# A change to a kernel

A Trainium2 kernel in raw Bass. Each change is traced through the code before it is run; then its result is given, and at the end why.

## The inputs

From the reference program:

~~~python
D_MODEL = 1024
BATCH = 1
SEQ = 512
DEPTH = 1
CHUNK = 64
N_HEADS = D_MODEL // 128
HEAD_DIM = 64
ATT_W = N_HEADS * HEAD_DIM
Q_BLOCK = 128
CONV_C = D_MODEL // 2
CONV_K = 31
PEER_HEADS = 8
PEER_DK = 128
PEER_DHALF = PEER_DK // 2
N_KEYS = 128
N_EXPERTS = N_KEYS * N_KEYS
PEER_TOPK = 16
PEER_BLOCK = 128
ALPHA = (2.0 * DEPTH) ** 0.25
BETA = (8.0 * DEPTH) ** -0.25
LN_EPS = 1e-5
SPLIT_SIZES = (ATT_W, ATT_W, ATT_W, N_HEADS, CONV_C, CONV_C, D_MODEL, D_MODEL)
IN_WIDTH = int(sum(SPLIT_SIZES))
kernel_name = "hybrid_fox_conformer_peer_block"
_drawn_inputs = setup_inputs
def setup_inputs(seed: int = 0) -> dict:
    key = jax.random.key(seed)
    ks = jax.random.split(key, 24)
    f32 = jnp.float32
    nrm = lambda k, shp: jax.random.normal(k, shp, f32)
    L, D = DEPTH, D_MODEL
    return {
        "x": nrm(ks[0], (BATCH, SEQ, D)),
        "c": nrm(ks[1], (BATCH, D)),
        "w_mod": nrm(ks[2], (L, D, 6 * D)) * (0.5 * D ** -0.5),
        "b_mod": nrm(ks[3], (L, 6 * D)) * 0.02,
        "w_in": nrm(ks[4], (L, D, IN_WIDTH)) * D ** -0.5,
        "b_f": jax.random.uniform(ks[5], (L, N_HEADS), f32, 1.0, 5.0),
        "conv_w": nrm(ks[6], (L, CONV_K, CONV_C)) * CONV_K ** -0.5,
        "conv_b": nrm(ks[7], (L, CONV_C)) * 0.02,
        "conv_ln_g": 1.0 + 0.02 * nrm(ks[8], (L, CONV_C)),
        "conv_ln_b": 0.02 * nrm(ks[9], (L, CONV_C)),
        "w_attn_out": nrm(ks[10], (L, ATT_W, D)) * (ATT_W ** -0.5 * BETA),
        "w_conv_out": nrm(ks[11], (L, CONV_C, D)) * (CONV_C ** -0.5 * BETA),
        "w_out": nrm(ks[12], (L, D, D)) * (D ** -0.5 * BETA),
        "ln1_g": 1.0 + 0.02 * nrm(ks[13], (L, D)),
        "ln1_b": 0.02 * nrm(ks[14], (L, D)),
        "peer_wq": nrm(ks[15], (L, D, PEER_HEADS * PEER_DK)) * D ** -0.5,
        "peer_sub_keys": nrm(ks[16], (L, 2, N_KEYS, PEER_DHALF)) * PEER_DHALF ** -0.5,
        "peer_u": nrm(ks[17], (L, N_EXPERTS, D)) * D ** -0.5,
        "peer_v": nrm(ks[18], (L, N_EXPERTS, D)) * BETA,
        "ln2_g": 1.0 + 0.02 * nrm(ks[19], (L, D)),
        "ln2_b": 0.02 * nrm(ks[20], (L, D)),
    }
def setup_inputs(seed=0):
    import zlib
    import numpy as np
    out = dict(_drawn_inputs(seed))
    spreads = {}
    factors = {'conv_b': 3.061, 'conv_ln_g': 3.967, 'conv_ln_b': 4.261, 'ln2_g': 2.835, 'ln2_b': 2.949}
    for name, (base, spread) in spreads.items():
        noise = np.random.default_rng([zlib.crc32(name.encode()), seed]).standard_normal(out[name].shape)
        drawn = base * np.exp(spread * noise) if base else spread * noise
        out[name] = __import__('jax').numpy.asarray(drawn.astype(out[name].dtype))
    for name, factor in factors.items():
        out[name] = (out[name] * factor).astype(out[name].dtype)
    return out
~~~

## The kernel

This version passes the check below. Parts that the changes do not touch are left out, as marked.

~~~python
from contextlib import ExitStack
import concourse.bass as bass
from concourse import mybir
F32 = mybir.dt.float32
F32R = mybir.dt.float32r
I32 = mybir.dt.int32
U32 = mybir.dt.uint32
ALU = mybir.AluOpType
ACT = mybir.ActivationFunctionType
AX = mybir.AxisListType.X
P = 128
D = 1024
T = 512
KD = D // P
TT = T // P
# ... lines 16 to 19 left out
CC = 512
CT = CC // P
TAPS = 31
PH = 8
NK = 128
TOPK = 16
# ... lines 26 to 29 left out
HALF = D // 2
Q0, K0, F0, V0, C0, G0 = 0, 4, 8, 9, 13, 21
Y0, O0, W0, NBLK = 37, 45, 53, 61
RAW = 4
SPL = 3
STREAM = [("mod", 0), ("mod", 8), ("mod", 1), ("mod", 9), ("w", 0), ("mod", 2), ("w", 1), ("mod", 10), ("w", 2)]
# ... lines 36 to 41 left out
AT_STREAM = {e: s for s, e in enumerate(STREAM)}
# ... lines 43 to 46 left out
TD = TT - 1
TN = TD * P
TB = 32
NTB = TN // TB
TOK = 4
WIDE = 8
NBT = P // TOK
NG = CH // GR
# ... lines 55 to 75 stand in the diff
        base = (nc.sbuf_base + 31) // 32 * 32
        def sb(name, shape, dt, kb):
            return nc.alloc_sbuf_tensor_at(name, shape, dt, offset=base + int(kb * KB))
        def sem(name):
            return ctx.enter_context(nc.semaphore(name))
        bank = [ctx.enter_context(nc.psum_tensor(f"bank{i}", [P, 512], F32)) for i in range(8)]
        act_hi = sb("act_hi", [P, KD, T], F32R, 0)
        act_lo = sb("act_lo", [P, KD, T], F32R, 16)
# ... lines 84 to 113 left out
        x2s = sb("x2s", [P, D], F32, 100)
        sc2 = sb("sc2", [P, 2 * PH, NK], F32, 112)
# ... lines 116 to 122 stand in the diff
        wf = sb("wf", [P, 2, TN], F32, 84)
        vhi = sb("vhi", [P, VR, HALF], F32R, 104)
        vlo = sb("vlo", [P, VR, HALF], F32R, 112)
        eh = sb("eh", [P, GR, TN], F32R, 120)
        el = sb("el", [P, GR, TN], F32R, 132)
        vraw = sb("vraw", [P, VR, HALF], F32, 144)
# ... lines 129 to 140 left out
        def small(name, shape, dt):
            n = 4
            for s in shape[1:]:
                n *= s
            t = nc.alloc_sbuf_tensor_at(name, shape, dt, offset=base + cur[0])
            cur[0] += (n + 31) // 32 * 32
            return t
        ident = small("ident", [P, P], F32)
        iota = small("iota", [P, NK], F32)
# ... lines 150 to 152 left out
        convw = small("convw", [P, CT, TAPS], F32)
        convv = small("convv", [P, 3, CT], F32)
        bf = small("bf", [HEADS, 1], F32)
        stats = small("stats", [P, TT, 2, 6], F32)
        mv = small("mv", [P, TT, 2], F32)
        sq = small("sq", [P, 4, TT], F32)
        att_s = small("att_s", [P, 4, TT], F32)
        idxN = small("idxN", [P, SLOTS], I32)
# ... lines 161 to 166 stand in the diff
        sv = sb("sv", [P, PH, 2, TOPK], F32, 105)
        si = sb("si", [P, PH, 2, TOPK], U32, 106)
        sif = sb("sif", [P, PH, 2, TOPK], F32, 107)
        cv = sb("cv", [P, PH, TOPK], F32, 108)
        pos = sb("pos", [P, PH, TOPK], U32, 108.5)
        posf = sb("posf", [P, PH, TOPK], F32, 109)
        sel = sb("sel", [P, 2, PH, TOPK], F32, 109.5)
        gsum = sb("gsum", [P, 2, PH], F32, 110.5)
        selI = sb("selI", [P, 2, P], I32, 111)
# ... lines 176 to 182 stand in the diff
        x_in = [sem(f"x_in{t}") for t in range(TT)]
        c_in = sem("c_in")
# ... lines 185 to 226 left out
        conv_mm = sem("conv_mm")
# ... lines 228 to 246 left out
        sc_mm = sem("sc_mm")
        sc_read = sem("sc_read")
        gate_sub = sem("gate_sub")
        gate_exp = sem("gate_exp")
        sel_r = sem("sel_r")
        eq_r = sem("eq_r")
        eqm_r = sem("eqm_r")
        xs_mm = sem("xs_mm")
        xs_r = sem("xs_r")
# ... lines 256 to 261 stand in the diff
        gel_out = [sem(f"gel_out{i}") for i in range(2)]
        back_in = [sem(f"back_in{i}") for i in range(3)]
        ug_in = [sem(f"ug_in{i}") for i in range(RING)]
# ... lines 265 to 269 left out
        vg_in = [sem(f"vg_in{i}") for i in range(RING)]
# ... lines 271 to 293 left out
            def link(self, ins):
                self.n += 1
                ins.then_inc(self.s, 1)
                self.eng.wait_ge(self.s, self.n)
        def need(eng, s, value):
            if value > 0:
                eng.wait_ge(s, value)
# ... lines 301 to 327 left out
                else:
                    pe.wait_ge(z_act, by_act.index(m) + 1)
# ... lines 330 to 338 stand in the diff
        block = ctx.enter_context(nc.Block())
        @block.sync
        def _(sp):
            sp.dma_start(cs[:], cb.broadcast_to([P, D])).then_inc(c_in, 16)
            for s in range(RAW):
                sp.dma_start(raw[:, s, :], w_modt[STREAM[s][1]]).then_inc(raw_in[s], 16)
                sp.dma_start(xres[:, s, :], x[s * P:(s + 1) * P, :]).then_inc(x_in[s], 16)
            for dst, src in ((bmod[:], b_modc), (bf[:], b_fc), (convw[:], conv_wc), (convv[:], conv_vec)):
                sp.dma_start(dst, src).then_inc(small_in, 16)
            def stream(s):
                kind, n = STREAM[s]
                if s >= RAW:
                    sp.wait_ge(raw_free, s - RAW + 1)
                sp.dma_start(raw[:, s % RAW, :], w_modt[n] if kind == "mod" else wblk[n]).then_inc(raw_in[s % RAW], 16)
            s_f = AT_STREAM[("w", C0 + 2)]
            for s in range(RAW, s_f):
                stream(s)
            sp.wait_ge(f_ready, 1)
# ... lines 357 to 364 stand in the diff
                             keys_t[side]).then_inc(small_in, 16)
            def load_u(c):
                vector, pool_own = low_before(c - RAW + 1)
                need(sp, u_lo, vector)
                need(sp, u_lo_pool, pool_own)
                sp.dma_start(raw[:, c % RAW, :], u_t[c]).then_inc(u_in[c % RAW], 16)
            def load_v(g, k, half):
                n, c = half * GR + k, chunk(GR * g + k)
                need(sp, v_lo, 16 * g + n - VR + 1)
                src = v_half[c, half]
                sp.dma_start(vraw[:, n % VR, :], src).then_inc(v_in[n % VR], 16)
            sp.wait_ge(raw_free, len(STREAM))
            def store_gel(m):
                sp.wait_ge(gel_r, 4 * m + 4)
                sp.dma_start(gel_dram[m], gelz[:, m % 2 * 4:m % 2 * 4 + 4, :]).then_inc(gel_out[m % 2], 16)
# ... lines 380 to 383 left out
            def load_g(q):
                need(sp, w_mul, 4 * q - 4)
                c = chunk(4 * q)
                sp.dma_start(gring[:, q % 2], gates_dram[:, :, c:c + 4, :].rearrange("b p i t -> p b i t")
                             ).then_inc(g_in[q % 2], 16)
            def load_back(pr):
                m = chunk(2 * pr) // 4
                sp.wait_ge(u_mm, CH)
                sp.wait_ge(w_mul, 2 * pr - 4)
                sp.wait_ge(gel_out[m % 2], 16 * (m // 2 + 1))
# ... lines 394 to 400 stand in the diff
                load_v(0, k, 0)
            for c in range(PRE, PRE + RAW):
# ... lines 403 to 422 left out
            for g in range(NG):
                if g == ROW_GROUP:
                    sp.wait_ge(x1_out, 16)
                    sp.dma_start(xfin[:, 0:TD, :], x1_dram[1:TT].rearrange("t p d -> p t d")).then_inc(x1_in, 16)
                    sp.dma_start(xfin[:, TD, :], x1_dram[0]).then_inc(x1_in, 16)
                    for i in range(2):
                        sp.dma_start(rows2[:, 1 + i, :], rows[2 + i:3 + i].broadcast_to([P, D])).then_inc(fin_in, 16)
# ... lines 430 to 434 left out
            for i, t in enumerate((TD, 0, 1)):
                sp.wait_ge(y_p, i + 1)
                r = (t + 1) % TT * P
                sp.dma_start(out[r:r + P, :], xfin[:, t, :]).then_inc(y_out, 16)
            for half in range(2):
                sp.wait_ge(y_r, half + 1)
                cut = slice(half * HALF, (half + 1) * HALF)
                sp.dma_start(out[TD * P:TT * P, cut], xfin[:, TD - 1, cut]).then_inc(y_out, 16)
            sp.wait_ge(y_out, 16 * (TT + 1))
        @block.gpsimd
        def _(pool):
            ch = Chain(pool, pch)
            ch.link(nc.gpsimd.memset(ident[:], 0.0))
            ch.link(nc.gpsimd.affine_select(out=ident[:], in_=ident[:], compare_op=ALU.not_equal, fill=1.0,
# ... lines 449 to 454 stand in the diff
            nc.gpsimd.memset(ka[DH:DH + 2, :, :], 1.0).then_inc(const_r, 1)
            pool.wait_ge(const_r, 1)
            pool.wait_ge(xa_r, 2)
            ch.link(nc.gpsimd.memset(mask[:], 0.0))
            nc.gpsimd.affine_select(out=mask[:], in_=mask[:], compare_op=ALU.is_ge, fill=NEG,
                                    base=T - P, pattern=[[-1, T]], channel_multiplier=1).then_inc(mask_r, 1)
# ... lines 461 to 466 left out
            for k in range(1, TAPS):
                ch.link(nc.gpsimd.tensor_scalar(ptmp[:], hc[:, i, k:k + T], convw[:, i, k:k + 1], None, ALU.mult))
                ch.link(nc.gpsimd.tensor_tensor(conv[:, i, :], conv[:, i, :], ptmp[:], ALU.add))
# ... lines 470 to 472 left out
                pool.dma_start(xres[:, t, :], x[t * P:(t + 1) * P, :]).then_inc(x_again, 16)
            for i in range(2):
# ... lines 475 to 480 stand in the diff
            pool.wait_ge(row_in, 32)
            for i, t in enumerate((3, 2)):
                pool.wait_ge(xa_r, 3 + i)
                gain_bias(xres, outg, rows1, t).then_inc(x1_p, 1)
            pool.wait_ge(x1_p, 2)
            pool.wait_ge(x1_r, 2)
# ... lines 487 to 493 stand in the diff
                    in_offset=bass.IndirectOffsetOnAxis(ap=idxN[:, j:j + 1], axis=0)).then_inc(ug_in[j % RING], 16)
            def low_u(c):
# ... lines 496 to 512 stand in the diff
                    pool.wait_ge(dot_r, SLOTS - RING + n + 1)
                else:
                    pool.wait_ge(quad_mm, (n - RING) // 4 + 1)
                pool.indirect_dma_start(
                    out=ring[:, n % RING, :], out_offset=None, in_=v_tab,
                    in_offset=bass.IndirectOffsetOnAxis(ap=idxT[:, tok:tok + 1], axis=0)).then_inc(vg_in[n % RING], 16)
            pool.wait_ge(fin_in, 32)
            for i, t in enumerate((TD, 0, 1)):
                pool.wait_ge(xa_r, 6 + i + 1)
                nc.gpsimd.tensor_tensor(xfin[:, t, :], acc[:, t, :], rows2[:, 2, :], ALU.add).then_inc(y_p, 1)
        @block.scalar
        def _(act):
# ... lines 525 to 656 left out
            for n in range(W0, NBLK):
# ... lines 658 to 661 left out
                if n == W0:
                    act.wait_ge(xs_mm, 1)
                    for half in range(2):
                        nc.scalar.activation(x2s[:, half * HALF:(half + 1) * HALF], bank[2 + half][:, :],
                                             ACT.Copy).then_inc(xs_r, 1)
# ... lines 667 to 670 left out
            def gelu(c):
                m = c // 4
                act.wait_ge(u_mm, c + 1)
                if c >= PRE:
                    act.wait_ge(w_mul, c - PRE + 1)
# ... lines 676 to 678 left out
            def ahead(c):
                if c:
# ... lines 681 to 690 stand in the diff
                nc.scalar.activation(stage[:, s, :, t0:t0 + TOK].rearrange("p i t -> p t i"),
                                     bank[2 + b % 2][:, :].rearrange("p (t i) -> p t i", t=TOK),
# ... lines 693 to 721 stand in the diff
            def part_v(g, n, last=False):
                act.wait_ge(v_in[n % VR], 16 * (4 * g + n // VR + 1))
                before = v_before(n, last)
                if before is not None:
                    need(act, v_mm, 16 * g + before + 1)
                hi_slot, _ = v_slot(n, last)
                nc.scalar.activation(hi_slot, vraw[:, n % VR, :], ACT.Copy).then_inc(v_hi, 1)
            for j in range(FILL):
# ... lines 730 to 736 stand in the diff
                    part_v(0, j - 5)
            gelu(PRE - 1)
            def group(g, last=False):
                for k in range(GR):
                    if k == 0:
                        part_w(GR * g + GR - 1, GR - 1)
                    c = PRE + GR * g + k
# ... lines 744 to 752 left out
                if g == W_GROUP:
                    act.wait_ge(dot_r, SLOTS)
# ... lines 755 to 774 left out
        def _(dve):
# ... lines 776 to 781 left out
            def entry():
                s = done[0]
                kind, n = STREAM[s]
# ... lines 785 to 797 left out
            def scales(last, roots, between=lambda: None, shift=True, ts=slice(0, TT), meanwhile=None):
# ... lines 799 to 803 left out
                nc.vector.tensor_scalar(sq[:, 0, ts], mv[:, ts, 1], EPS, None, ALU.add).then_inc(var_r, 1)
# ... lines 805 to 846 left out
            for kd in range(KD + 1):
                if kd < KD:
# ... lines 849 to 851 left out
                    both = modc[:, kd:kd + 9:8]
                    nc.vector.tensor_tensor(both, both, bmod[:, kd:kd + 9:8], ALU.add).then_inc(mod_r, 1)
# ... lines 854 to 856 left out
            for n in range(G0):
                if n > 1:
                    until(n + 2)
                if n == F0:
                    dve.wait_ge(blk_mm, n + 1)
                    nc.vector.tensor_scalar(frow[:, 2, :], bank[z_bank[n]][0:HEADS, :], bf[:, 0:1], None,
                                            ALU.add).then_inc(f_log, 1)
# ... lines 864 to 949 left out
            dve.wait_ge(conv_mm, 1)
# ... lines 951 to 954 left out
            dve.wait_ge(conv_mm, 2)
            nc.vector.tensor_scalar(rbc[:, 0, :], bank[5][:, :], EPS, None, ALU.add).then_inc(conv_v, 1)
# ... lines 957 to 974 left out
            for j in range(4):
# ... lines 976 to 978 left out
                for r in range(2):
                    nc.vector.tensor_tensor(ga[:, 2 * j + r, :], ga[:, 2 * j + r, :], gb[:, 2 * j + r, :],
                                            ALU.add).then_inc(m_raw, 1)
                for r in range(2):
                    m = 2 * j + r
                    dve.wait_ge(a_hi, KD + m + 1)
# ... lines 985 to 997 left out
            def gate_bank(t, half):
# ... lines 999 to 1001 left out
                else:
                    dve.wait_ge(blk_mm, O0 + 4 * half + 4)
# ... lines 1004 to 1053 left out
            def low_u(c):
                if on_pool(c):
                    return
                dve.wait_ge(u_hi, c + 1)
                nc.vector.tensor_tensor(wlo[:, c % SPL, :], raw[:, c % RAW, :],
                                        whi[:, c % SPL, :].bitcast(F32), ALU.subtract).then_inc(u_lo, 1)
            def dot(j):
                dve.wait_ge(ug_in[j % RING], 16 * (j // RING + 1))
                nc.vector.scalar_tensor_tensor(out=ring[:, j % RING, :], in0=ring[:, j % RING, :], scalar=1.0,
                                               in1=x2s[:], op0=ALU.mult, op1=ALU.mult,
                                               accum_out=own_a[:, j:j + 1]).then_inc(dot_r, 1)
            dots = iter(range(SLOTS))
            def best(lists, top, idx, spare, between, free=None):
# ... lines 1067 to 1105 stand in the diff
                        shape = [P, PH, na, nb]
                        last = nc.vector.tensor_tensor(
                            dst[:, :, off:off + na * nb].rearrange("p h (a b) -> p h a b", b=nb),
                            src[:, :, 0, a:a + na].unsqueeze(3).broadcast_to(shape),
# ... lines 1110 to 1121 stand in the diff
                                        ALU.subtract).then_inc(gate_sub, 1)
                def compare(h):
                    shape = [P, TOPK, NCAND]
                    nc.vector.tensor_tensor(eq[:, h % 2], posf[:, h, :].unsqueeze(2).broadcast_to(shape),
# ... lines 1126 to 1132 stand in the diff
                compare(0)
# ... lines 1134 to 1160 stand in the diff
                link(nc.vector.tensor_copy(selI[:, 0, :], bank[2][:, 0:P]))
                link(nc.vector.tensor_scalar(selI[:, 1, :], selI[:, 0, :], NK - 1, None, ALU.bitwise_and))
                link(nc.vector.tensor_scalar(selI[:, 0, :], selI[:, 0, :], NK.bit_length() - 1, None,
# ... lines 1164 to 1174 stand in the diff
                                             ALU.is_equal))
                nc.vector.tensor_tensor(row[:, 0], selT[:, 1, part].unsqueeze(2).broadcast_to(shape), keys_of,
# ... lines 1177 to 1205 stand in the diff
                if g < BESIDE:
                    dve.wait_ge(gel_r, c + 1)
                    src = gelz[:, c % PS, :]
                else:
                    dve.wait_ge(back_in[pr % 3], 16 * ((pr - BESIDE * GR // 2) // 3 + 1))
                    src = gback[:, pr % 3, c % 2, :]
# ... lines 1212 to 1226 left out
            def wait_sum(g, half, t):
                if t < TD - 1 or (g == NG - 1 and half == 1):
                    dve.wait_ge(pv_mm, 2 * (TD - 1) * g + (TD - 1) * half + t + 1)
                else:
                    dve.wait_ge(v_mm, 16 * g + GR * half + GR)
            def add(g, half, first):
                for t in range(TD):
# ... lines 1234 to 1236 left out
                    src = pv_bank(g, half, t)[:, :]
                    if first:
                        nc.vector.tensor_copy(dst, src).then_inc(pv_add, 1)
                    else:
                        nc.vector.tensor_tensor(dst, dst, src, ALU.add).then_inc(pv_add, 1)
            def residual(t, half):
                cut = slice(half * HALF, (half + 1) * HALF)
                dve.wait_ge(pv_add, 2 * TD * (NG - 2))
# ... lines 1245 to 1252 left out
            def gated_sum(g, t, half):
                cut = slice(half * HALF, (half + 1) * HALF)
                dve.wait_ge(pv_add, 2 * TD * g + TD * half + t + 1)
# ... lines 1256 to 1271 left out
            def group(g, first=False, last=False):
# ... lines 1273 to 1310 left out
                for k in range(GR):
# ... lines 1312 to 1319 left out
                    if g == W_GROUP and k == 1:
                        dve.wait_ge(own_gel, 1)
                        nc.vector.tensor_tensor(own_a[:], own_a[:], own_g[:], ALU.mult).then_inc(own_w, 1)
# ... lines 1323 to 1330 left out
                    if g == W_GROUP and k > 5:
                        for i in (2 * k - 12, 2 * k - 11):
                            part = slice(i * QUAD, (i + 1) * QUAD)
                            nc.vector.tensor_tensor(wz[:, part, :],
                                                    wT[:, part].unsqueeze(2).broadcast_to([P, QUAD, QUAD]),
                                                    eye[:], ALU.mult).then_inc(wz_r, 1)
                if last:
                    for t in range(TD):
# ... lines 1339 to 1349 stand in the diff
                if j >= 5:
                    low_v(0, j - 5)
# ... lines 1352 to 1360 left out
            for half in range(2):
                finished(xfin, acc, rows2, TD - 1, slice(half * HALF, (half + 1) * HALF)).then_inc(y_r, 1)
        @block.tensor
        def _(pe):
# ... lines 1365 to 1384 left out
            def low_ready(n):
                pe.wait_ge(raw_free, AT_STREAM[("w", n)] + 1)
# ... lines 1387 to 1488 left out
            last.then_inc(conv_mm, 1)
# ... lines 1490 to 1494 left out
            last.then_inc(conv_mm, 1)
# ... lines 1496 to 1508 left out
            for half in range(2):
                for b in range(4):
                    if half == 0:
                        pe.wait_ge(a_lo, KD + 2 * b + 2)
# ... lines 1513 to 1523 left out
            pe.wait_ge(u_raw, 2 * KD)
# ... lines 1525 to 1532 left out
            def first_product(c, kds=range(KD)):
                if kds[0] == 0:
                    if on_pool(c):
                        pe.wait_ge(u_lo_pool, low_before(c + 1)[1])
                    else:
                        pe.wait_ge(u_lo, low_before(c + 1)[0])
                    need(pe, gel_r, c - 1)
                for kd in kds:
                    w = slice(kd * P, (kd + 1) * P)
                    last = three(bank[c % 2][:, 0:TN], whi[:, c % SPL, w], wlo[:, c % SPL, w],
# ... lines 1543 to 1600 stand in the diff
                pe.wait_ge(w_lo, GR * g + k + 1)
                for t in range(TD):
                    if k == 0:
                        need(pe, pv_add, 2 * TD * (g - 1) + TD * half + t + 1)
# ... lines 1605 to 1610 left out
            def quad(i):
                if i == 0:
                    pe.wait_ge(wz_r, 4)
                    pe.wait_ge(pv_add, 2 * TD * V_GROUP)
                for j in range(4):
                    n = 4 * i + j
                    pe.wait_ge(vg_in[n % RING], 16 * (n // RING + 1))
# ... lines 1618 to 1623 left out
            def beside(g, half, k):
                r = g - V_GROUP
                four = 0 <= r < 2
                first = 4 * r if r < 2 else 8 + 3 * (r - 2)
                if 0 <= r and (k in (3, 7) if half == 0 or four else k == 4):
                    i = first + 2 * half + (k == 7)
                    if i < QUAD:
                        quad(i)
            def group(g, last=False):
                for k in range(GR):
# ... lines 1634 to 1636 left out
                    if g == ROW_GROUP and k == 2:
                        pe.wait_ge(pv_add, 2 * TD * g)
# ... lines 1639 to 1642 left out
                if not last:
                    for k in range(GR):
                        second_product(g, k, 1)
                        if g == W_GROUP and k == 3:
                            pe.wait_ge(own_w, 1)
                            pe.wait_ge(gel_r, CH)
                            nc.tensor.transpose(bank[0][:, 0:P], own_a[:], ident[:]).then_inc(wT_mm, 1)
# ... lines 1650 to 1653 left out
            for t in range(TD):
                c = slice(t * P, (t + 1) * P)
                pe.wait_ge(pv_add, 2 * TD * (g - 1) + TD + t + 1)
# ... lines 1657 to 1662 left out
def kernel(**inputs):
# ... lines 1664 to 1675 left out
    gates = cbc + CC
# ... lines 1677 to 1708 left out
~~~

## The check

Each version is built for the chip and then run in the instruction-level simulator with its race detector on. The run must end, and the outputs must be finite and agree with the reference within bounds. A version can fail by a data race, a semaphore race, a deadlock, NaN or inf, wrong values, a read of memory that it has not written, or a refusal by the build. The simulator fills memory that was never written with NaN and refuses most reads of bytes that still belong to an earlier tile.

## Change 1, to the kernel above

~~~diff
--- before.py
+++ after.py
@@ -55,21 +55,33 @@
 SLOTS = PH * TOPK
 RING = 8
 QUAD = 32
-PRE_S, PRE_L, FILL = 14, 8, 8
-SPILL = TT * PRE_S + TD * PRE_L
+ORDER = (1, 2, 3, 0)
+STEPS = (16, 16, 24, 24)
+S_AT = (0, 16, 32, 56)
+FILL = 8
+SPILL = sum(STEPS)
 BESIDE = (CH - SPILL) // GR
 PRE = SPILL + FILL
 PS = 8
 VR = 4
-DOT_L = 0
-DOT_F = (1, 1, 1, 1, 1, 1, 1, 1)
+DOT_F = (0, 1, 1, 1, 1, 1, 1, 2)
 DOT_G = (3, 3, 3, 3, 3, 3, 3, 3)
-SEARCHING = (0, 1, 2, 3, 4, 5, 7)
+SEARCHING = ((0, 1, 2, 3, 4, 5, 7), (0, 1, 2, 3, 4, 5, 7), (4, 5, 7, 8), (4, 5, 7, 8))
+LOWS = ((1, 1, 1, 1, 1, 1, 1, 1, 1, 1, 1, 1, 1, 1, 1, 1, 0), (1, 2, 1, 3, 1, 2, 1, 1, 1, 2, 1, 2, 1, 2, 1, 2, 0))
+ONES = (0, 2, 0, 2, 0, 2, 1, 1, 1, 1, 1, 1, 1, 1, 1, 1, 0)
+LAID = TD - 1
+BUFS = 4
+SEL_UNIT, GATE_LEAD = 12, 4
+GATE_UNIT = [KD * GATE_LEAD + b * KD * (STEPS[2] - GATE_LEAD) // NBT for b in range(NBT)]
+EXP_STEP = (10, 10, 16, 16)
+SCATTERS = ((1,) * 6 + (13,), (1, 1, 1, 45), (1, 1, 1, 1))
+ZERO_AT = 2
 W_GROUP = BESIDE - 2
 V_GROUP = W_GROUP + 1
 ROW_GROUP = NG - 4
 assert len(DOT_F) == FILL and len(DOT_G) == GR
-assert TD * DOT_L * PRE_L + sum(DOT_F) + sum(DOT_G) * V_GROUP == SLOTS
+assert sum(DOT_F) + sum(DOT_G) * V_GROUP == SLOTS
+assert [sum(n) for n in LOWS] == [STEPS[0], STEPS[2]] and sum(ONES) * WIDE == P
 def build(nc, x, cb, b_modc, w_modt, wblk, b_fc, conv_wc, conv_vec, keys_t, u_t, u_tab, v_tab, rows, out):
     with ExitStack() as ctx:
         KB = 1024
@@ -116,7 +128,10 @@
         stage = sb("stage", [P, 2, NK, TB], F32, 120)
         eq = sb("eq", [P, 2, TOPK, NCAND], F32, 192)
         selT = sb("selT", [P, 3, P], F32, 199)
-        one = [sb(f"one{i}", [P, 2, WIDE, NK], F32, kb) for i, kb in enumerate((184, 112))]
+        one = [sb(f"one{i}", [P, 2, WIDE, NK], F32, 152 + 8 * i) for i in range(BUFS)]
+        selS = sb("selS", [P, SLOTS], I32, 190)
+        selW = sb("selW", [P, SLOTS], F32, 190.5)
+        zeros = sb("zeros", [P, HALF], F32, 132)
         ring = sb("ring", [P, RING, D], F32, 152)
         acc = sb("acc", [P, TT, D], F32, 184)
         gring = sb("gring", [P, 2, NTB, 4, TB], F32, 72)
@@ -161,6 +176,8 @@
         idxT = small("idxT", [P, P], I32)
         own_g = small("own_g", [P, SLOTS], F32)
         own_a = small("own_a", [P, SLOTS], F32)
+        tokI = small("tokI", [P, 2], I32)
+        tokF = small("tokF", [P, 3], F32)
         assert cur[0] <= nc.sbuf_usable_end - base, cur[0]
         mask = sb("mask", [P, T], F32, 85.5)
         keys = sb("keys", [P, 2 * NK], F32, 104)
@@ -176,7 +193,8 @@
         cand = sb("cand", [P, PH, NCAND], F32, 184)
         cand2 = sb("cand2", [P, PH, NCAND], F32, 186)
         ecand = sb("ecand", [P, PH, NCAND], F32, 188)
-        gates_dram = nc.dram_tensor("gates_by_key", [NTB, P, NK, TB], F32, kind="Internal").ap()
+        gates_flat = nc.dram_tensor("gates_by_key", [NTB * P * NK * TB, 1], F32, kind="Internal").ap()
+        gates_dram = gates_flat.rearrange("(b p i t) o -> b p i (t o)", p=P, i=NK, t=TB)
         gel_dram = nc.dram_tensor("gelu_ahead", [SPILL // 4, P, 4, TN], F32, kind="Internal").ap()
         x1_dram = nc.dram_tensor("x_after_first", [TT, P, D], F32, kind="Internal").ap()
         small_in = sem("small_in")
@@ -256,6 +274,9 @@
         selT_mm = sem("selT_mm")
         selT_sb = sem("selT_sb")
         one_r = sem("one_r")
+        zero_r = sem("zero_r")
+        zero_out = sem("zero_out")
+        gate_add = sem("gate_add")
         gt_mm = sem("gt_mm")
         gt_sb = sem("gt_sb")
         stage_out = [sem(f"stage_out{i}") for i in range(2)]
@@ -330,9 +351,8 @@
         def tri(q):
             return P * q * (q + 1) // 2
         v_half = v_tab.rearrange("(c e) (h d) -> c h e d", e=P, h=2)
-        S_AT = (0, PRE_S, 2 * PRE_S, 3 * PRE_S + PRE_L)
         def on_pool(c):
-            return any(c - c0 - 2 in SEARCHING for c0 in S_AT)
+            return any(c - c0 - 2 in steps for c0, steps in zip(S_AT, SEARCHING))
         def low_before(c):
             theirs = sum(on_pool(i) for i in range(c))
             return c - theirs, theirs
@@ -357,8 +377,16 @@
             for h in range(HEADS):
                 sp.dma_start(qa[DH:DH + 1, h, :], frow[h:h + 1, 0, :]).then_inc(aug_in, 16)
                 sp.dma_start(ka[DH + 1:DH + 2, h, :], frow[h:h + 1, 1, :]).then_inc(aug_in, 16)
+            first_zero = AT_STREAM[("w", O0 + ZERO_AT)]
             for s in range(s_f, len(STREAM)):
                 stream(s)
+                z = s - first_zero
+                if z == 0:
+                    sp.wait_ge(zero_r, 1)
+                if 0 <= z < 2 * (P // TB):
+                    part = gates_dram[z // 2, :, z % 2 * (NK // 2):(z % 2 + 1) * (NK // 2), :]
+                    sp.dma_start(part.rearrange("p (a i) t -> p a (i t)", a=4),
+                                 zeros[:].unsqueeze(1).broadcast_to([P, 4, HALF])).then_inc(zero_out, 16)
             sp.wait_ge(const_r, 2)
             for side in range(2):
                 sp.dma_start(keys[side * DH:(side + 1) * DH, side * NK:(side + 1) * NK],
@@ -394,7 +422,8 @@
                 sp.dma_start(gback[:, pr % 3], gel_dram[m, :, 2 * (pr % 2):2 * (pr % 2) + 2, :]
                              ).then_inc(back_in[pr % 3], 16)
             for i in range(2):
-                sp.wait_ge(stage_out[i], 16 * (NTB // 2))
+                sp.wait_ge(stage_out[i], 16 * (LAID * NBT // 16))
+            sp.wait_ge(gate_add, 16 * SLOTS)
             for i in range(2):
                 load_g(i)
             for k in range(VR):
@@ -449,6 +478,7 @@
                                             base=0, pattern=[[-1, P]], channel_multiplier=1))
             nc.gpsimd.iota(iota[:], pattern=[[1, NK]], base=0, channel_multiplier=0,
                            allow_small_or_imprecise_dtypes=True)
+            nc.gpsimd.iota(tokI[:], pattern=[[0, 2]], base=0, channel_multiplier=1)
             nc.gpsimd.memset(consts[:], 1.0 / CC)
             ch.link(nc.gpsimd.memset(hc[:, :, 0:TAPS - 1], 0.0))
             ch.link(nc.gpsimd.memset(qa[DH:DH + 2, :, :], 1.0))
@@ -475,6 +505,8 @@
                 pool.dma_start(rows1[:, 1 + i, :], rows[i:i + 1].broadcast_to([P, D])).then_inc(row_in, 16)
             pool.wait_ge(blk_mm, O0)
             nc.gpsimd.memset(keys[:], 0.0).then_inc(const_r, 1)
+            pool.wait_ge(conv_mm, 2)
+            nc.gpsimd.memset(zeros[:], 0.0).then_inc(zero_r, 1)
             def gain_bias(dst, src, rows_of, t):
                 ch.link(nc.gpsimd.tensor_tensor(src[:, t, :], src[:, t, :], rows_of[:, 1, :], ALU.mult))
                 return nc.gpsimd.tensor_tensor(dst[:, t, :], src[:, t, :], rows_of[:, 2, :], ALU.add)
@@ -487,7 +519,8 @@
             pool.dma_start(x1_dram.rearrange("t p d -> p t d"), xres[:]).then_inc(x1_out, 16)
             def gather(j):
                 if j == 0:
-                    pool.wait_ge(sel_r, 1)
+                    pool.wait_ge(sel_r, TT)
+                    pool.wait_ge(gt_mm, NBT * LAID)
                 need(pool, dot_r, j - RING + 1)
                 pool.indirect_dma_start(
                     out=ring[:, j % RING, :], out_offset=None, in_=u_tab,
@@ -496,17 +529,29 @@
                 pool.wait_ge(u_hi, c + 1)
                 nc.gpsimd.tensor_tensor(wlo[:, c % SPL, :], raw[:, c % RAW, :], whi[:, c % SPL, :].bitcast(F32),
                                         ALU.subtract).then_inc(u_lo_pool, 1)
-            issued = 0
-            for t in range(TT):
-                for i in SEARCHING:
-                    low_u(S_AT[t] + i + 2)
-                if t > 1 and DOT_L:
-                    for j in range(issued, DOT_L * PRE_L * (t - 1) + RING):
-                        gather(j)
-                    issued = DOT_L * PRE_L * (t - 1) + RING
-            for j in range(issued, SLOTS):
+            def scatter(n):
+                if n == 0:
+                    pool.wait_ge(sel_r, 1)
+                    pool.wait_ge(zero_out, 16 * 2 * (P // TB))
+                if n % TOPK == 0:
+                    need(pool, gate_add, 16 * n)
+                pool.indirect_dma_start(
+                    out=gates_flat, out_offset=bass.IndirectOffsetOnAxis(ap=selS[:, n:n + 1], axis=0),
+                    in_=selW[:, n:n + 1], in_offset=None, compute_op=ALU.add).then_inc(gate_add, 16)
+            for i in SEARCHING[0]:
+                low_u(S_AT[0] + i + 2)
+            scattered = 0
+            for s in range(1, TT):
+                for i, count in zip(SEARCHING[s], SCATTERS[s - 1]):
+                    low_u(S_AT[s] + i + 2)
+                    for n in range(scattered, scattered + count):
+                        scatter(n)
+                    scattered += count
+            for n in range(scattered, SLOTS):
+                scatter(n)
+            for j in range(SLOTS):
                 gather(j)
-            pool.wait_ge(selT_sb, 1)
+            pool.wait_ge(selT_sb, TT - 1)
             for n in range(P):
                 tok = n % 4 * QUAD + n // 4
                 if n < RING:
@@ -681,10 +726,12 @@
                     gelu(c - 1)
                 if c + 2 < CH:
                     part_u(c + 2)
-            def gates(t, b):
-                n = NBT * (t - 1) + b
+            def gates(l, b):
+                n = NBT * l + b
                 blk, t0 = n // (TB // TOK), b % (TB // TOK) * TOK
                 s = blk % 2
+                if n == 0:
+                    act.wait_ge(zero_out, 16 * 2 * (P // TB))
                 if t0 == 0 and blk > 1:
                     act.wait_ge(stage_out[s], 16 * (blk // 2))
                 act.wait_ge(gt_mm, n + 1)
@@ -693,29 +740,21 @@
                                      ACT.Copy).then_inc(gt_sb, 1)
                 if t0 == TB - TOK:
                     act.wait_ge(gt_sb, n + 1)
-                    act.dma_start(gates_dram[blk], stage[:, s]).then_inc(stage_out[s], 16)
-            def selecting(t, c0):
-                for j in range(PRE_S):
-                    ahead(c0 + j)
-                    if j == 9:
-                        act.wait_ge(gate_sub, t + 1)
+                    act.dma_start(gates_dram[P // TB + blk], stage[:, s]).then_inc(stage_out[s], 16)
+            def selecting(s):
+                for j in range(STEPS[s]):
+                    ahead(S_AT[s] + j)
+                    if j == EXP_STEP[s]:
+                        act.wait_ge(gate_sub, s + 1)
                         nc.scalar.activation(sel[:, 1, :, :], cv[:], ACT.Exp).then_inc(gate_exp, 1)
-            def laying(t, c0):
-                for b in range(NBT):
-                    if b % 4 == 0:
-                        ahead(c0 + b // 4)
-                    gates(t, b)
+                    if s >= TT - LAID:
+                        for b in range(NBT):
+                            if GATE_UNIT[b] // KD == j:
+                                gates(s - TT + LAID, b)
             part_u(0)
             part_u(1)
-            selecting(0, 0)
-            c0 = PRE_S
-            for t in range(1, TT):
-                selecting(t, c0)
-                c0 += PRE_S
-                if t > 1:
-                    laying(t - 1, c0)
-                    c0 += PRE_L
-            laying(TT - 1, c0)
+            for s in range(TT):
+                selecting(s)
             def part_w(c, k):
                 act.wait_ge(w_mul, c + 1)
                 nc.scalar.activation(eh[:, k, :], wf[:, k % 2, :], ACT.Copy).then_inc(w_hi, 1)
@@ -730,7 +769,7 @@
                 ahead(SPILL + j)
                 if j == 4:
                     for i in range(2):
-                        act.wait_ge(stage_out[i], 16 * (NTB // 2))
+                        act.wait_ge(stage_out[i], 16 * (LAID * NBT // 16))
                 if j >= 4:
                     part_w(j - 4, j - 4)
                 if j >= 5:
@@ -1067,39 +1106,53 @@
                 for o, v in zip(top, lists):
                     last = nc.vector.max(o[:, 0:8], v)
                 link(last)
-                between()
+                between(1)
                 for o, v, i in zip(top, lists, idx):
                     nc.vector.max_index(i[:, 0:8], o[:, 0:8], v)
-                between()
+                between(2)
                 for o, v, w in zip(top, lists, spare):
                     last = nc.vector.match_replace(w, o[:, 0:8], v, NEG)
                 link(last)
                 if free is not None:
                     nc.vector.nop().then_inc(free, 1)
-                between()
+                between(3)
                 for o, w in zip(top, spare):
                     last = nc.vector.max(o[:, 8:16], w)
                 link(last)
-                between()
+                between(4)
                 for o, w, i in zip(top, spare, idx):
                     last = nc.vector.max_index(i[:, 8:16], o[:, 8:16], w)
                 link(last)
-                between()
+                between(5)
             both = [(h, s) for h in range(PH) for s in range(2)]
             heads = range(PH)
-            def select(t, c0):
-                split = [0]
-                def ahead():
-                    if split[0] < PRE_S:
-                        low_u(c0 + split[0] + 2)
-                        split[0] += 1
-                ahead()
-                dve.wait_ge(sc_mm, t + 1)
-                best([bank[4 + h // 2][:, (h % 2) * 256 + s * NK:(h % 2) * 256 + (s + 1) * NK] for h, s in both],
-                     [sv[:, h, s, :] for h, s in both], [si[:, h, s, :] for h, s in both],
-                     [sc2[:, 2 * h + s, :] for h, s in both], ahead, sc_read)
+            def select(s):
+                t = ORDER[s]
+                lays = s - TT + LAID
+                made = [0, 0]
+                def beside(point):
+                    if lays >= 0 and point == 1:
+                        transposed(s - 1)
+                    lows, ones = LOWS[lays >= 0][point], ONES[point] if lays >= 0 else 0
+                    for i in range(max(lows, ones)):
+                        if i < ones:
+                            one_hots(lays, made[1])
+                            made[1] += 1
+                        if i < lows:
+                            low_u(S_AT[s] + made[0] + 2)
+                            made[0] += 1
+                beside(0)
+                dve.wait_ge(sc_mm, s + 1)
+                best([bank[4 + h // 2][:, (h % 2) * 256 + e * NK:(h % 2) * 256 + (e + 1) * NK] for h, e in both],
+                     [sv[:, h, e, :] for h, e in both], [si[:, h, e, :] for h, e in both],
+                     [sc2[:, 2 * h + e, :] for h, e in both], beside, sc_read)
                 link(nc.vector.tensor_copy(sif[:], si[:]))
-                link(nc.vector.tensor_scalar(sif[:, :, 0, :], sif[:, :, 0, :], float(NK), None, ALU.mult))
+                if s == 0:
+                    nc.vector.tensor_scalar(sif[:, :, 0, :], sif[:, :, 0, :], float(TB), None, ALU.mult)
+                    link(nc.vector.tensor_scalar(sif[:, :, 1, :], sif[:, :, 1, :], float(NK * TB), tokF[:, 2:3],
+                                                 ALU.mult, ALU.add))
+                else:
+                    link(nc.vector.tensor_scalar(sif[:, :, 0, :], sif[:, :, 0, :], float(NK), None, ALU.mult))
                 for src, dst in ((sv, cand), (sif, ecand)):
                     off = 0
                     for a, na, nb in RECTS:
@@ -1110,12 +1163,10 @@
                             src[:, :, 1, 0:nb].unsqueeze(2).broadcast_to(shape), ALU.add)
                         off += na * nb
                 link(last)
-                while split[0] < 7:
-                    ahead()
+                beside(6)
                 best([cand[:, h, :] for h in heads], [cv[:, h, :] for h in heads],
-                     [pos[:, h, :] for h in heads], [cand2[:, h, :] for h in heads], lambda: None)
-                while split[0] < 8:
-                    ahead()
+                     [pos[:, h, :] for h in heads], [cand2[:, h, :] for h in heads], lambda point: None)
+                beside(7)
                 nc.vector.tensor_copy(posf[:], pos[:])
                 link(nc.vector.tensor_copy(gsum[:, 1, :], cv[:, :, 0]))
                 nc.vector.tensor_tensor(cv[:], cv[:], gsum[:, 1, :].unsqueeze(2).broadcast_to([P, PH, TOPK]),
@@ -1126,7 +1177,7 @@
                                             iota[:, 0:NCAND].unsqueeze(1).broadcast_to(shape),
                                             ALU.is_equal).then_inc(eq_r, 1)
                 def numbered(h):
-                    dve.wait_ge(eq_r, 8 * t + (h + 1))
+                    dve.wait_ge(eq_r, 8 * s + (h + 1))
                     nc.vector.tensor_tensor(eq[:, h % 2], eq[:, h % 2],
                                             ecand[:, h, :].unsqueeze(1).broadcast_to([P, TOPK, NCAND]),
                                             ALU.mult).then_inc(eqm_r, 1)
@@ -1134,27 +1185,29 @@
                 compare(1)
                 numbered(0)
                 for h in heads:
-                    ahead()
+                    beside(8 + h)
                     if h + 1 < PH:
                         numbered(h + 1)
-                    dve.wait_ge(eqm_r, 8 * t + (h + 1))
+                    dve.wait_ge(eqm_r, 8 * s + (h + 1))
                     link(nc.vector.tensor_reduce(sel[:, 0, h, :], eq[:, h % 2], AX, ALU.add))
                     if h + 2 < PH:
                         compare(h + 2)
-                dve.wait_ge(gate_exp, t + 1)
+                beside(16)
+                dve.wait_ge(gate_exp, s + 1)
                 link(nc.vector.tensor_reduce(gsum[:, 0, :], sel[:, 1, :, :], AX, ALU.add))
                 link(nc.vector.reciprocal(gsum[:, 1, :], gsum[:, 0, :]))
-                to = sel[:, 1, :, :] if t else own_g[:].rearrange("p (h k) -> p h k", k=TOPK)
+                weights = {0: selW, TT - 1: own_g}
+                numbers = {0: selS, TT - 1: idxN}
+                to = weights[s][:].rearrange("p (h k) -> p h k", k=TOPK) if s in weights else sel[:, 1, :, :]
                 last = nc.vector.tensor_tensor(to, sel[:, 1, :, :],
                                                gsum[:, 1, :].unsqueeze(2).broadcast_to([P, PH, TOPK]), ALU.mult)
-                if t == 0:
-                    last = nc.vector.tensor_copy(idxN[:].rearrange("p (h k) -> p h k", k=TOPK), sel[:, 0, :, :])
+                if s in numbers:
+                    link(last)
+                    last = nc.vector.tensor_copy(numbers[s][:].rearrange("p (h k) -> p h k", k=TOPK), sel[:, 0, :, :])
                 last.then_inc(sel_r, 1)
-                while split[0] < PRE_S:
-                    ahead()
-            def transposed(t):
-                dve.wait_ge(selT_mm, t + 1)
-                if t == 0:
+            def transposed(s):
+                dve.wait_ge(selT_mm, s)
+                if ORDER[s] == 0:
                     nc.vector.tensor_copy(idxT[:], bank[2][:, 0:P]).then_inc(selT_sb, 1)
                     return
                 nc.vector.tensor_copy(selT[:, 2, :], bank[2][:, P:2 * P])
@@ -1164,11 +1217,13 @@
                                              ALU.logical_shift_right))
                 link(nc.vector.tensor_copy(selT[:, 0:2, :], selI[:]))
                 nc.vector.nop().then_inc(selT_sb, 1)
-            def one_hots(t, o):
+            def one_hots(l, o):
                 shape = [P, WIDE, NK]
-                n = P // WIDE * (t - 1) + o
-                need(dve, gt_mm, 2 * n - 2)
-                row = one[o % 2]
+                n = P // WIDE * l + o
+                if n == 0:
+                    dve.wait_ge(xs_r, 2)
+                need(dve, gt_mm, 2 * (n - BUFS) + 2)
+                row = one[n % BUFS]
                 part = slice(o * WIDE, (o + 1) * WIDE)
                 keys_of = iota[:].unsqueeze(1).broadcast_to(shape)
                 link(nc.vector.tensor_tensor(row[:, 1], selT[:, 0, part].unsqueeze(2).broadcast_to(shape), keys_of,
@@ -1177,29 +1232,15 @@
                                         ALU.is_equal)
                 nc.vector.tensor_tensor(row[:, 1], row[:, 1], selT[:, 2, part].unsqueeze(2).broadcast_to(shape),
                                         ALU.mult).then_inc(one_r, 1)
-            def laying(t, c0):
-                one_hots(t, 0)
-                for o in range(P // WIDE):
-                    if o + 1 < P // WIDE:
-                        one_hots(t, o + 1)
-                    if o % 2 == 1:
-                        low_u(c0 + o // 2 + 2)
-                        for _ in range(DOT_L):
-                            dot(next(dots))
+            nc.vector.tensor_scalar(tokI[:, 1:2], tokI[:, 1:2], TB.bit_length() - 1, None, ALU.logical_shift_right)
+            link(nc.vector.tensor_scalar(tokI[:, 0:1], tokI[:, 0:1], TB - 1, None, ALU.bitwise_and))
+            link(nc.vector.tensor_copy(tokF[:, 0:2], tokI[:]))
+            link(nc.vector.tensor_scalar(tokF[:, 2:3], tokF[:, 1:2], float(P * NK * TB), tokF[:, 0:1],
+                                         ALU.mult, ALU.add))
             low_u(0)
             low_u(1)
-            select(0, 0)
-            transposed(0)
-            dve.wait_ge(xs_r, 2)
-            c0 = PRE_S
-            for t in range(1, TT):
-                select(t, c0)
-                c0 += PRE_S
-                if t > 1:
-                    laying(t - 1, c0)
-                    c0 += PRE_L
-                transposed(t)
-            laying(TT - 1, c0)
+            for s in range(TT):
+                select(s)
             def weigh(g, k):
                 n = GR * g + k
                 c, q, pr = chunk(n), n // 4, n // 2
@@ -1339,11 +1380,14 @@
                         last_sum(t, 0)
             for j in range(FILL):
                 low_u(SPILL + j + 2)
+                if j == 1:
+                    transposed(TT - 1)
                 for _ in range(DOT_F[j]):
                     dot(next(dots))
                 if j == 4:
                     for i in range(2):
-                        dve.wait_ge(stage_out[i], 16 * (NTB // 2))
+                        dve.wait_ge(stage_out[i], 16 * (LAID * NBT // 16))
+                    dve.wait_ge(gate_add, 16 * SLOTS)
                 if j >= 4:
                     weigh(0, j - 4)
                     low_w(0, j - 4)
@@ -1543,58 +1587,55 @@
                                  act_hi[:, kd, P:T], act_lo[:, kd, P:T], kd == 0, kd == KD - 1)
                 if kds[-1] == KD - 1:
                     last.then_inc(u_mm, 1)
-            def retrieval_scores(t):
-                need(pe, sc_read, t)
+            def retrieval_scores(s):
+                t = ORDER[s]
+                need(pe, sc_read, s)
                 for h in range(PH):
                     last = mm(bank[4 + h // 2][:, (h % 2) * 256:(h % 2 + 1) * 256], qT[:, h, t * P:(t + 1) * P],
                               keys[:], start=True, stop=True)
                 last.then_inc(sc_mm, 1)
-            def sel_T(t):
-                pe.wait_ge(sel_r, t + 1)
+            def sel_T(s):
+                pe.wait_ge(sel_r, s + 1)
                 pe.wait_ge(xs_r, 2)
-                need(pe, selT_sb, t)
-                need(pe, gt_sb, NBT * (t - 1))
-                for r in range(2):
-                    if t or r == 0:
-                        last = nc.tensor.transpose(bank[2][:, r * P:(r + 1) * P],
-                                                   sel[:, r, :, :].rearrange("p h k -> p (h k)"), ident[:])
+                need(pe, selT_sb, s - 1)
+                need(pe, gt_sb, NBT * (s - TT + LAID))
+                for r in range(2 if ORDER[s] else 1):
+                    src = sel[:, r, :, :].rearrange("p h k -> p (h k)")
+                    last = nc.tensor.transpose(bank[2][:, r * P:(r + 1) * P], src, ident[:])
                 last.then_inc(selT_mm, 1)
-            def token_gates(t, b):
-                n = NBT * (t - 1) + b
+            def token_gates(l, b):
+                n = NBT * l + b
                 pe.wait_ge(one_r, n // 2 + 1)
                 need(pe, gt_sb, n - 1)
                 if b == 0:
-                    pe.wait_ge(selT_sb, t + 1)
-                row = one[n // 2 % 2]
+                    pe.wait_ge(selT_sb, l + 1)
+                row = one[n // 2 % BUFS]
                 for j in range(TOK):
                     i = n % 2 * TOK + j
                     last = mm(bank[2 + b % 2][:, j * NK:(j + 1) * NK], row[:, 0, i, :], row[:, 1, i, :],
                               start=True, stop=True)
                 last.then_inc(gt_mm, 1)
-            def selecting(t, c0):
-                for j in range(PRE_S):
-                    first_product(c0 + j)
-                    if j == PRE_S // 2 and t + 1 < TT:
-                        retrieval_scores(t + 1)
-            def laying(t, c0):
-                for b in range(NBT):
-                    token_gates(t, b)
-                    first_product(c0 + b // 4, range(b % 4 * 2, b % 4 * 2 + 2))
+            def selecting(s):
+                lays = s - TT + LAID
+                for unit in range(STEPS[s] * KD):
+                    if lays >= 0:
+                        if unit == SEL_UNIT:
+                            sel_T(s - 1)
+                        for b in range(NBT):
+                            if GATE_UNIT[b] == unit:
+                                token_gates(lays, b)
+                    if s + 1 < TT and unit == STEPS[s] * KD // 2:
+                        retrieval_scores(s + 1)
+                    first_product(S_AT[s] + unit // KD, (unit % KD,))
             retrieval_scores(0)
-            selecting(0, 0)
-            sel_T(0)
-            c0 = PRE_S
-            for t in range(1, TT):
-                selecting(t, c0)
-                c0 += PRE_S
-                if t > 1:
-                    laying(t - 1, c0)
-                    c0 += PRE_L
-                sel_T(t)
-            laying(TT - 1, c0)
-            for c in range(SPILL, PRE):
-                first_product(c)
-            pe.wait_ge(gt_sb, NBT * TD)
+            for s in range(TT):
+                selecting(s)
+            for unit in range(FILL * KD):
+                if unit == SEL_UNIT:
+                    sel_T(TT - 1)
+                first_product(SPILL + unit // KD, (unit % KD,))
+            pe.wait_ge(selT_sb, TT - 1)
+            pe.wait_ge(gt_sb, NBT * LAID)
             def second_product(g, k, half):
                 n = half * GR + k
                 pe.wait_ge(v_lo, 16 * g + n + 1)
~~~

### Trace

1. The hunks, in order:
   - Constants: `ORDER`, `STEPS`, `S_AT`, `SEARCHING`, `LOWS`, `ONES`, `LAID = 2`, `BUFS = 4`, `GATE_UNIT`, `SCATTERS`.
   - Buffers: `one` becomes four 8 KiB buffers from 152. `selS` is at 190, `selW` at 190.5, `zeros` at 132. `tokI` and `tokF` are small.
   - DRAM: `gates_flat`, with `gates_dram` as a view of it.
   - Semaphores: `zero_r`, `zero_out`, `gate_add`.
   - SP: eight zeroing DMAs, then new waits before `load_g`.
   - Pool: iota, memset of `zeros`, `scatter`, a later `gather`.
   - ACT: `gates` inside `selecting`.
   - DVE: `beside`, flat addresses at s=0, `transposed` and `one_hots` moved.
   - PE: per-unit products, with `sel_T` and `token_gates` inside them.

2. Counts. `SPILL = 16+16+24+24 = 80`, the old 4*14+3*8 = 80, so `PRE` = 88 and `BESIDE` = 6 stay. `V_GROUP` = 5, and 8 + 24*5 = 128 dots. `LOWS` sums to 16 and 24, so low parts run 2..17, 18..33, 34..57, 58..81, and the fill takes 82..89 without a gap. `ONES` sums to 16, and 16*8 = 128. The zip lengths are 7/7, 4/4, 4/4; scatters issued there are 19+48+4 = 71, and the tail loop issues 57.

3. Does the flat address match the layout? The layout is ((b*128+p)*128+i)*32+t. At s=0 `sif[:,:,0]*32` supplies i and `sif[:,:,1]*4096 + tokF[2]` supplies p, with `tokF[2] = (tok>>5)*524288 + (tok&31)`. The maximum is below 2^21, so it is exact in fp32. Tile 1 takes blocks 0..3. ACT writes `P//TB + blk`, which is 4..7 for tile 2 and 8..11 for tile 3. All twelve blocks are covered.

4. Who writes `tokI` and `tokF` first? The Pool iota fills both columns with the partition number. Later Pool steps feed DVE through the first half of the kernel. The two integer operations touch separate columns, and the linked second one stands before the copy. The copy and the final sum are linked too. An immediate beside a [P,1] pointer scalar is allowed.

5. Zeroing. `part` is [P,64,32], viewed as [P,4,512], equal to the broadcast `zeros`. z = 0..7 gives 128 on `zero_out`; both waiters ask 16*8 = 128. Stream blocks 47..60 number 14, enough for eight. Pool waits `conv_mm` 2 before the memset; PE prints both increments before the loop on `a_lo`, while SP has loaded through block 46. No cycle shows. Any earlier tenants of KiB 132..134 are in lines left out. `stage` (120..152) is first written after ACT's wait on `zero_out`.

6. Can scatters collide? The Trainium skill (DMA: Bandwidth & Descriptors) says repeated destination indices in one accumulate lose addends, and so do accumulates in flight on the same bytes. One scatter has 128 different tokens, hence different addresses. Sixteen in flight are one head's distinct experts. At n=16, 32, ..., 112, `need(pool, gate_add, 16 * n)` demands all earlier completions. Since that is the full total issued so far, no partial mix of increments meets it. ACT's stage DMAs write blocks 4 and up, never 0..3.

7. Readers of the gates. SP waits `stage_out[i]` ≥ 16*(64//16) = 64; eight blocks over two slots give 64 each. It also waits `gate_add` ≥ 2048. DVE waits both before `weigh`, hence before `acc` replaces `selS` and `selW`. `selS` and `selW` (190..191) sit between `ecand` at 188 and `eq` at 192; `cand` spacing of 2 KiB implies `ecand` ends by 190.

8. `one` shares 152..184 with `ring`. `gather` now waits `sel_r` 4 and `gt_mm` 64, after PE's last read. `one_hots` n waits `gt_mm` ≥ 2*(n-4)+2: n=4 asks 2, n=15 asks 24, n=31 asks 56. Those are the tokens of buffer n-4. The old gather's own wait was `sel_r` 1, met earlier than the first `one_hots` in step 2.

9. Transposes. `sel_T(1)`, `sel_T(2)`, `sel_T(3)` raise `selT_mm` to 1, 2, 3; `transposed(s)` waits s. `token_gates` at l=0 and l=1 waits `selT_sb` 1 and 2. Pool and PE at the end wait 3. `sel` is rewritten only after `transposed(s-1)` saw its transpose end.

10. `sel_T(2)` has `need(pe, gt_sb, NBT * (s - TT + LAID))` = 0, yet bank 2 was read by ACT for n=30. Is that open? It runs at unit 12 of step 3, and at unit 8 `first_product(57)` waited `gel_r` ≥ 56. `gelu(55)` is issued by `ahead(56)`, after ACT's gate for b=31 (unit 187, j=23). The Trainium skill (PSUM) calls the ACT queue strict FIFO, and grouped operations in this kernel already signal by their last one. So the read is over. `sel_T(3)` asks 32 of 64, but `first_product(81)` waited `gel_r` 80, issued after all 64 gates. Narrow, but closed.

11. Deadlock in step 2. DVE's m-th low part needs ACT's `ahead` at j=m-1, hence gates with unit below 8(m-1). For m=10 that is b ≤ 7, buffers through n=3, made at point 3. For m=16 it is b ≤ 17, n=8, made. For m=24 it is b ≤ 30, n=15, made earlier at point 15. The other way, n=15 asks b=23 at unit 147, and 21 lows let PE pass unit 180. ACT's exp at j=16 needs `gate_sub`, which follows point 7 with twelve lows, needing only j=11 and gates b ≤ 11 (n=5, made). `retrieval_scores(3)` at unit 96 needs `sc_read`, signalled before point 3.

12. Pool's first scatter waits `sel_r` 1 after low part 18. DVE's select(0) needs parts up to 17 only. Later Pool parts 19..66 wait only on DMA completions and ACT. SP's new `gate_add` wait precedes loads from c=88, while the scatters need nothing from 88 on.

13. Fill phase. `transposed(3)` at j=1 needs PE unit 12, thus part 81, already made. ACT's `part_v` at j=7 overwrites `sel` only after `u_mm` 87, later than the transpose. `own_g`, `idxN` and `idxT` come from ORDER[3] = 0, the token tile that the dots and rows expect.

14. Weighing. Nothing printed leads to a certain failure. The riskiest access is the group of concurrent accumulating scatters, closed by `need(pool, gate_add, 16 * n)` and the final 16*SLOTS waits. Next is the bank 2 rewrite, closed by the `gel_r` wait. What stays open is how a detector bounds an indirect destination, and the hidden tenants near `zeros`. The forecast is a pass.

Verdict before the run: it passes the check (chance of passing: 75 in 100).

### Result

The version passed the check. It also gave the right result on a Trainium2 chip.

## Why change 1 passed

A near version deadlocked:

~~~text
DeadlockException: Deadlock detected!
simulate(): machine quiescent with 20 timeline(s) still parked — deadlock:
  core 0 I-13533: parked on SemWait { wait: SyncWait { sync_type: semaphore, id: 182, ant_name: Some("one_r"), wait_mode: sem_ge_imm, wait_value: Some(12), wait_reg: None }, receive_overhead_ns: 12 }
  core 0 I-1980: parked on SemWait { wait: SyncWait { sync_type: semaphore, id: 221, ant_name: Some("u_hi"), wait_mode: sem_ge_imm, wait_value: Some(63), wait_reg: None }, receive_overhead_ns: 35 }
[cut]
~~~

From that version to this one:

~~~diff
--- before.py
+++ after.py
@@ -69,5 +69,5 @@
 SEARCHING = ((0, 1, 2, 3, 4, 5, 7), (0, 1, 2, 3, 4, 5, 7), (4, 5, 7, 8), (4, 5, 7, 8))
 LOWS = ((1, 1, 1, 1, 1, 1, 1, 1, 1, 1, 1, 1, 1, 1, 1, 1, 0), (1, 2, 1, 3, 1, 2, 1, 1, 1, 2, 1, 2, 1, 2, 1, 2, 0))
-ONES = (0, 2, 0, 2, 0, 1, 1, 1, 1, 1, 1, 1, 1, 1, 1, 1, 1)
+ONES = (0, 2, 0, 2, 0, 2, 1, 1, 1, 1, 1, 1, 1, 1, 1, 1, 0)
 LAID = TD - 1
 BUFS = 4
@@ -1136,10 +1136,10 @@
                     lows, ones = LOWS[lays >= 0][point], ONES[point] if lays >= 0 else 0
                     for i in range(max(lows, ones)):
+                        if i < ones:
+                            one_hots(lays, made[1])
+                            made[1] += 1
                         if i < lows:
                             low_u(S_AT[s] + made[0] + 2)
                             made[0] += 1
-                        if i < ones:
-                            one_hots(lays, made[1])
-                            made[1] += 1
                 beside(0)
                 dve.wait_ge(sc_mm, s + 1)
~~~

The easiest place to break is the interleave in select(2). The rule comes from the code: a one-hot group must precede every DVE low part whose `u_hi` depends on gates using that group.

`GATE_UNIT[22]` is 32 + 5*22 = 142, so ACT issues that gate at j=17. PE's `token_gates` for b=22 first needs `one_r` 12. DVE's 19th low part is c=52, needs `u_hi` 53, and gets it from ACT's `ahead(50)` at j=18, behind gate 22.

In the near version the twelfth one-hot group came at point 12, after that point's low part, which was the 19th. DVE needed ACT, ACT needed PE, and PE needed the group DVE had not made. The message shows PE's side, `one_r` 12. Its `u_hi` 63 is Pool's `low_u(62)`, a bystander; DVE's parked line is cut, likely `u_hi` 53.

Here `ONES` puts the twelfth group at point 11, and `if i < ones:` stands before `if i < lows:`. Only 16 low parts precede it, the last needing ACT's j=15. By count, either edit alone would clear this group (not run).

The trace in hindsight. The forecast was right. Step 11 decided it, testing low parts against gates at m=10, 16 and 24; it skipped m=19, where the near version stops, but its rule covers it.

Step 11 is false in "21 lows": `LOWS[1]` gives 22 before point 15. Step 5 is false in "SP has loaded through block 46": `stream(s)` precedes the wait, so block 47 is issued too. Neither changes the finding.

Step 7's end of `ecand` was inferred from spacing, and step 5 left the tenants near `zeros` to omitted lines. The pass settles the doubts about these and the indirect scatter for the simulator's check; the chip run shows only a right result.

To carry over. When producer groups are interleaved with other waiting work on one engine, count for each group how many waiting steps precede it and which gates the other engine must finish before releasing the last of them. Include the order inside one interleave point.
